# A change to a kernel

A Trainium2 kernel in Tile. Each change is traced through the code before it is run; then its result is given, and at the end why.

## The inputs

From the reference program:

~~~python
D_MODEL = 1024
BATCH = 1
SEQ = 1024
DEPTH = 2
GRID_W = 64
CTX_LEN = 256
N_EVEN = (DEPTH + 1) // 2
N_ODD = DEPTH // 2
DEEPNORM_ALPHA = (2 * DEPTH) ** 0.25
DEEPNORM_BETA = (8 * DEPTH) ** -0.25
LN_EPS = 1e-6
RMS_EPS = 1e-6
LRU_WIDTH = D_MODEL
LRU_HEADS = 16
LRU_HEAD_DIM = LRU_WIDTH // LRU_HEADS
CONV_W = 4
LRU_C = 8.0
FNET_GROUPS = 4
FNET_WIDTH = D_MODEL // 2
FNET_GROUP_DIM = FNET_WIDTH // FNET_GROUPS
MIX0_WIDTH = LRU_WIDTH + FNET_WIDTH
IN0_WIDTH = 2 * MIX0_WIDTH
MLA_HEADS = 16
Q_LORA = 256
KV_LORA = 128
QK_NOPE = 64
QK_ROPE = 32
V_DIM = 64
QK_DIM = QK_NOPE + QK_ROPE
MLA_WIDTH = MLA_HEADS * V_DIM
IN1_WIDTH = Q_LORA + KV_LORA + QK_ROPE + MLA_WIDTH
ROPE_PAIRS = QK_ROPE // 4
ROPE_THETA = 10000.0
ATTN_SCALE = QK_DIM ** -0.5
Q_BLOCK = 128
kernel_name = 'hybrid_rglru_fnet_mla_dit'
_drawn_inputs = setup_inputs
def setup_inputs(seed: int = 0) -> dict:
    key = jax.random.key(seed)
    keys = iter(jax.random.split(key, 40))
    def normal(shape, scale):
        return jax.random.normal(next(keys), shape, jnp.float32) * scale
    D = D_MODEL
    a0 = jax.random.uniform(next(keys), (N_EVEN, 2, LRU_WIDTH), jnp.float32, 0.9, 0.999)
    s = a0 ** (1.0 / LRU_C)
    lru_lambda = jnp.log(s) - jnp.log1p(-s)
    return {
        'x': normal((BATCH, SEQ, D), 1.0),
        'c': normal((BATCH, D), 1.0),
        'ctx': normal((BATCH, CTX_LEN, D), 1.0),
        'c_ctx': normal((D,), 1.0),
        'ada_w': normal((DEPTH, D, 3 * D), D ** -0.5),
        'ada_b': normal((DEPTH, 3 * D), 0.02),
        'ln_g': 1.0 + normal((DEPTH, D), 0.02),
        'ln_b': normal((DEPTH, D), 0.02),
        'w_in_rf': normal((N_EVEN, D, IN0_WIDTH), D ** -0.5),
        'conv_w': normal((N_EVEN, CONV_W, LRU_WIDTH), CONV_W ** -0.5),
        'conv_b': normal((N_EVEN, LRU_WIDTH), 0.02),
        'lru_gate_w': normal((N_EVEN, 2, 2, LRU_HEADS, LRU_HEAD_DIM, LRU_HEAD_DIM), LRU_HEAD_DIM ** -0.5),
        'lru_gate_b': normal((N_EVEN, 2, 2, LRU_WIDTH), 0.02),
        'lru_lambda': lru_lambda,
        'fnet_w': normal((N_EVEN, FNET_GROUPS, FNET_GROUP_DIM, FNET_GROUP_DIM), FNET_GROUP_DIM ** -0.5),
        'fnet_b': normal((N_EVEN, FNET_WIDTH), 0.02),
        'w_out_rf': normal((N_EVEN, MIX0_WIDTH, D), MIX0_WIDTH ** -0.5 * DEEPNORM_BETA),
        'w_in_mla': normal((N_ODD, D, IN1_WIDTH), D ** -0.5),
        'q_norm_g': 1.0 + normal((N_ODD, Q_LORA), 0.02),
        'kv_norm_g': 1.0 + normal((N_ODD, KV_LORA), 0.02),
        'w_uq': normal((N_ODD, Q_LORA, MLA_HEADS * QK_DIM), Q_LORA ** -0.5),
        'w_ukv': normal((N_ODD, KV_LORA, MLA_HEADS * (QK_NOPE + V_DIM)), KV_LORA ** -0.5),
        'w_out_mla': normal((N_ODD, MLA_WIDTH, D), MLA_WIDTH ** -0.5 * DEEPNORM_BETA),
    }
def setup_inputs(seed=0):
    import zlib
    import numpy as np
    out = dict(_drawn_inputs(seed))
    spreads = {}
    factors = {'lru_gate_b': 8.0, 'fnet_b': 8.0, 'q_norm_g': 8.0, 'kv_norm_g': 8.0}
    for name, (base, spread) in spreads.items():
        noise = np.random.default_rng([zlib.crc32(name.encode()), seed]).standard_normal(out[name].shape)
        drawn = base * np.exp(spread * noise) if base else spread * noise
        out[name] = jnp.asarray(drawn.astype(out[name].dtype))
    for name, factor in factors.items():
        out[name] = (out[name] * factor).astype(out[name].dtype)
    return out
~~~

## The kernel

This version passes the check below. Parts that the changes do not touch are left out, as marked.

~~~python
from contextlib import ExitStack
import numpy as np
import concourse.bass as bass
import concourse.tile as tile
from concourse import mybir
F32 = mybir.dt.float32
F32R = mybir.dt.float32r
AF = mybir.ActivationFunctionType
ALU = mybir.AluOpType
AX = mybir.AxisListType
PSUM = bass.MemoryType.PSUM
DRAM = bass.MemoryType.DRAM
P = 128
D = 1024
NC = 256
NL = 1024
T = NC + NL
KT = D // P
NT = T // P
H = 16
ALPHA = 4.0 ** 0.25
SCALE = 96.0 ** -0.5
LN_EPS = 1e-6
RMS_EPS = 1e-6
PB = 4
WA = 6
CH3 = ((0, 512), (512, 512), (1024, 256))
def _body(ctx, tc, ap, out, dbg=None):
    nc = tc.nc
    V, S, G, TE = nc.vector, nc.scalar, nc.gpsimd, nc.tensor
    dbg = dbg or {}
    def load(o, i):
        nc.sync.dma_start(out=o, in_=i)
    def f(x):
        return x.bitcast(F32)
    def pool(name, bufs=1, space=None, side=None):
        st = ExitStack()
        kw = {} if space is None else {"space": space}
        if side:
            kw["side"] = side
        p = st.enter_context(tc.tile_pool(name=name, bufs=bufs, reuse_waits="tile", **kw))
        return p, st.close
    def copy(eng, o, i):
        if eng is S:
            S.copy(out=o, in_=i)
        else:
            eng.tensor_copy(out=o, in_=i)
    def split(hi, lo, src, eh, el):
        copy(eh, hi, src)
        el.tensor_tensor(out=lo, in0=src, in1=f(hi), op=ALU.subtract)
    def mm3(o, lh, ll, rh, rl, start, stop):
        TE.matmul(o, lh, rh, start=start, stop=False)
        TE.matmul(o, lh, rl, start=False, stop=False)
        TE.matmul(o, ll, rh, start=False, stop=stop)
    const, const_c = pool("const")
    dram = ctx.enter_context(tc.tile_pool(name="dram", bufs=1, space=DRAM))
    ident = const.tile([P, P], F32, name="ident")
    load(ident, ap["ident"])
    vec = const.tile([P, ap["vec"].shape[1]], F32, name="vec")
# ... lines 60 to 65 left out
    def vv(n, i=0, w=1):
        return vec[:, off[n] + i : off[n] + i + w]
    lam = vv("lam", 0, 16)
    vpos = const.tile([P, 16], F32, name="vpos")
    vneg = const.tile([P, 16], F32, name="vneg")
    sp_p, sp_c = pool("sp")
    t0 = sp_p.tile([P, 16], F32, name="sp0")
    t1 = sp_p.tile([P, 16], F32, name="sp1")
    t2 = sp_p.tile([P, 16], F32, name="sp2")
    V.tensor_scalar(out=t0, in0=lam, scalar1=-1.0, scalar2=None, op0=ALU.mult)
    V.tensor_tensor(out=t1, in0=lam, in1=t0, op=ALU.min)
    S.activation(out=t1, in_=t1, func=AF.Exp)
    V.tensor_scalar(out=t2, in0=t1, scalar1=2.0, scalar2=None, op0=ALU.add)
    V.reciprocal(out=t2, in_=t2)
    V.tensor_tensor(out=t1, in0=t1, in1=t2, op=ALU.mult)
    V.tensor_tensor(out=t2, in0=t1, in1=t1, op=ALU.mult)
    NS = 8
    V.tensor_scalar(out=vneg, in0=t2, scalar1=2.0 / (2 * NS + 1), scalar2=2.0 / (2 * NS - 1), op0=ALU.mult, op1=ALU.add)
    for k in range(NS - 2, -1, -1):
        V.tensor_tensor(out=vneg, in0=vneg, in1=t2, op=ALU.mult)
        V.tensor_scalar(out=vneg, in0=vneg, scalar1=2.0 / (2 * k + 1), scalar2=None, op0=ALU.add)
    V.tensor_tensor(out=vneg, in0=vneg, in1=t1, op=ALU.mult)
    V.tensor_scalar(out=t0, in0=t0, scalar1=0.0, scalar2=None, op0=ALU.max)
    V.tensor_tensor(out=vpos, in0=vneg, in1=t0, op=ALU.add)
    V.tensor_scalar(out=vneg, in0=vpos, scalar1=-8.0, scalar2=None, op0=ALU.mult)
    V.tensor_scalar(out=vpos, in0=vpos, scalar1=8.0, scalar2=None, op0=ALU.mult)
    sp_c()
    cw = const.tile([P, 512], F32, name="cw")
    sw = const.tile([P, 512], F32, name="sw")
    z_ps, z_psc = pool("z_ps", 2, space=PSUM)
    g_ps, g_psc = pool("g_ps", 2, space=PSUM)
    def gtile(nm):
        return g_ps.tile([P, 512], F32, tag="g", name=nm)
    cond = const.tile([P, KT, 32], F32, name="cond")
    V.memset(cond, 0.0)
    cnd = const.tile([P, KT, 2], F32, name="cnd")
    load(cnd, ap["cond"])
    sgc = const.tile([P, KT, 2], F32, name="sgc")
    S.activation(out=sgc, in_=cnd, func=AF.Sigmoid)
    V.tensor_tensor(out=cond[:, :, 0:2], in0=cnd, in1=sgc, op=ALU.mult)
    mod = const.tile([P, 2, 2, 16], F32, name="mod")
    gate_dr = dram.tile([2, 2, D], F32, name="gate_dr")
    ut_p, ut_c = pool("ut", side="left")
    uh = [ut_p.tile([P, T], F32R, name=f"uh{k}") for k in range(KT)]
    ul = [ut_p.tile([P, T], F32R, name=f"ul{k}") for k in range(KT)]
    w_p, w_c = pool("w0", 2, side="left")
    ada_p, ada_c = pool("ada", side="right")
    def ada_mm(acc, w, kt, start, stop):
        for j in range(4):
            TE.matmul(acc[32 * j : 32 * j + 32, :], cond[:, kt, :], w[:, 512 * j : 512 * j + 512],
                      start=start, stop=stop, tile_position=(0, 32 * j))
    def ada_units(src, row, nm):
        us = []
        for kt in range(KT):
            def u(kt=kt):
                w = aw_p.tile([P, 2048], F32, tag="adaw", name=f"adaw{nm}{kt}")
                load(w, src[kt])
                acc = gtile(f"ada{nm}{kt}")
                ada_mm(acc, w, kt, True, True)
                if kt == 0:
                    V.tensor_copy(out=row, in_=acc)
                else:
                    V.tensor_tensor(out=row, in0=row, in1=acc, op=ALU.add)
            us.append(u)
        return us
    def ada_mod(l, row):
        tr = gtile(f"adatr{l}").rearrange("p (b c) -> p b c", b=4)
        for b in range(4):
            TE.transpose(tr[:, b, :], row[:, P * b : P * b + P], ident)
        bias = vv(f"adab{l}", 0, 16).rearrange("p (j b) -> p j b", b=4)
        for m in range(2):
            V.tensor_tensor(out=mod[:, l, m, :].rearrange("p (j b) -> p j b", b=4),
                            in0=tr.rearrange("p b (j r) -> p j b r", r=32)[:, :, :, m],
                            in1=bias, op=ALU.add)
        V.tensor_scalar(out=mod[:, l, :, 8:16], in0=mod[:, l, :, 8:16], scalar1=1.0, scalar2=None, op0=ALU.add)
    def ada_gate(row):
        gb = ada_p.tile([P, 512], F32, name="adagb")
        load(gb, ap["adab_g"])
        V.tensor_tensor(out=row, in0=row, in1=gb, op=ALU.add)
        for l in range(2):
            for hf in range(2):
                j = 2 * l + hf
                load(gate_dr[l][:, 512 * hf : 512 * hf + 512], row[32 * j : 32 * j + 2, :])
    a0_p, a0_c = pool("adaw0", 8, side="right")
    fw = a0_p.tile([P, 512], F32, bufs=1, name="fw")
    dft = [a0_p.tile([P, P], F32, bufs=1, name=n) for n in ("cosd", "sind")]
    def ada_part(h):
        acc = gtile(f"ada0{h}")
        for kt in range(KT):
            w = a0_p.tile([P, 512], F32, tag="adaw", name=f"adaw0{h}{kt}")
# ... lines 156 to 159 left out
        row = a0_p.tile([P, P], F32, tag="row", bufs=2, name=f"adarow0{h}")
        V.tensor_copy(out=row, in_=acc[:, 0:P])
        tr = gtile(f"adatr0{h}")
# ... lines 163 to 168 left out
        V.tensor_scalar(out=mod[:, 0, :, 8 + 2 * h : 10 + 2 * h], in0=mod[:, 0, :, 8 + 2 * h : 10 + 2 * h],
                        scalar1=1.0, scalar2=None, op0=ALU.add)
    xt_p, xt_c = pool("xt", 3, side="right")
    def u0(kt):
        x = xt_p.tile([P, T], F32, tag="xt", name=f"xt{kt}")
        load(x, ap["x_cm"][:, kt, :])
        for m, (a, b) in ((1, (0, NC)), (0, (NC, T))):
            V.tensor_scalar(out=x[:, a:b], in0=x[:, a:b], scalar1=mod[:, 0, m, 8 + kt : 9 + kt],
                            scalar2=mod[:, 0, m, kt : kt + 1], op0=ALU.mult, op1=ALU.add)
        split(uh[kt], ul[kt], x, S, V)
    def fold_dft():
        load(fw, ap["fw"])
        for d, n, o in zip(dft, ("cosd", "sind"), (cw, sw)):
            load(d, ap[n])
            ps = gtile(f"ps_{n}")
            TE.matmul(ps, d, fw, start=True, stop=True)
            S.copy(out=o, in_=ps)
    row1 = ada_p.tile([P, 512], F32, name="adarow1")
    rowg = ada_p.tile([P, 512], F32, name="adarowg")
    ada_work = ada_units(ap["ada_1"], row1, "m") + [lambda: ada_mod(1, row1)]
    ada_work += ada_units(ap["ada_g"], rowg, "g") + [lambda: ada_gate(rowg)]
    y_dr = dram.tile([12, P, T], F32, name="y_dr")
    def spread(work, n, i):
        return work[len(work) * i // n : len(work) * (i + 1) // n]
    def in0(m, work=()):
        wh, wl = ws.pop(m) if m in ws else w0_load(m)
        z = z_ps.tile([P, 1536], F32, tag="z", name=f"z{m}")
        for kt in range(KT):
            for wi, ui in ((wh, uh), (wh, ul), (wl, uh)):
                for a, n in CH3:
                    TE.matmul(z[:, a : a + n], wi[:, kt, :], ui[kt][:, a : a + n],
                              start=(kt == 0 and ui is uh and wi is wh),
                              stop=(kt == KT - 1 and wi is wl))
            for u in spread(work, KT, kt):
                u()
        return z
    def w0_load(m):
        w = w_p.tile([P, KT, P], F32, tag="w", name=f"w0_{m}")
        load(w, ap["w0"][m])
        wh = w_p.tile([P, KT, P], F32R, tag="wh", name=f"w0h_{m}")
        wl = w_p.tile([P, KT, P], F32R, tag="wl", name=f"w0l_{m}")
        split(wh, wl, w, V, G)
        return wh, wl
    ws = {}
    for h in range(4):
# ... lines 214 to 223 left out
    def silu_gate(m, p, work=()):
        z = in0(12 + m, work)
        sg = p.tile([P, T], F32, tag="sg", name=f"sg{m}")
        S.activation(out=sg, in_=z[:, :T], func=AF.Sigmoid)
        V.tensor_tensor(out=sg, in0=sg, in1=z[:, :T], op=ALU.mult)
        return sg
    def put(m, y):
        load(y_dr[m], y)
    lru, lru_c = pool("lru", side="right")
    def conv(j, work=()):
        z = in0(j, work)
        xc = lru.tile([P, T], F32, tag="xc", bufs=2, name=f"xc{j}")
        S.activation(out=xc, in_=z[:, :T], func=AF.Identity, scale=vv("convw", 4 * j + 1), bias=vv("convb", j))
        for k in (0, 2, 3):
            for s, e in ((0, NC), (NC, T)):
                lo, hi = max(s, s + 1 - k), min(e, e + 1 - k)
                V.scalar_tensor_tensor(out=xc[:, lo:hi], in0=z[:, lo + k - 1 : hi + k - 1],
                                       scalar=vv("convw", 4 * j + k), in1=xc[:, lo:hi], op0=ALU.mult, op1=ALU.add)
        gw = lru.tile([P, 4, P], F32, tag="gw", name=f"gw{j}")
        load(gw, ap["gw"][j])
        gh = lru.tile([P, 4, P], F32R, tag="gh", name=f"gh{j}")
        gl = lru.tile([P, 4, P], F32R, tag="gl", name=f"gl{j}")
        split(gh, gl, gw, V, G)
        xh = lru.tile([P, T], F32R, tag="xh", name=f"xh{j}")
        xl = lru.tile([P, T], F32R, tag="xl", name=f"xl{j}")
        split(xh, xl, xc, V, V)
        return xc, gh, gl, xh, xl
    def lt(nm):
        return lru.tile([P, T], F32, tag="lt", bufs=9, name=nm)
    def gate_units(j, c):
        xc, gh, gl, xh, xl = c
        gt = {}
        us = []
        for d in range(2):
            for g in range(2):
                for a, n in CH3:
                    def u(d=d, g=g, a=a, n=n):
                        if a == 0:
                            gt[d, g] = lt(f"gate{d}{g}_{j}")
                        ps = gtile(f"gps{j}{d}{g}{a}")
                        i = 2 * d + g
                        mm3(ps[:, :n], gh[:, i, :], gl[:, i, :], xh[:, a : a + n], xl[:, a : a + n], True, True)
                        S.activation(out=gt[d, g][:, a : a + n], in_=ps[:, :n], func=AF.Sigmoid, bias=vv("gateb", 4 * j + i))
                    us.append(u)
        return us, gt
    def lru_chain(j, xc, gt):
        hs = []
        th, aa = [], []
        for d in range(2):
            th.append(lt(f"th{d}_{j}"))
            S.activation(out=th[d], in_=gt[d, 0], func=AF.Tanh, scale=vpos[:, 8 * d + j : 8 * d + j + 1])
        for d in range(2):
            aa.append(lt(f"aa{d}_{j}"))
            S.activation(out=aa[d], in_=gt[d, 0], func=AF.Exp, scale=vneg[:, 8 * d + j : 8 * d + j + 1])
        for d in range(2):
            G.tensor_tensor(out=gt[d, 1], in0=gt[d, 1], in1=xc, op=ALU.mult)
        for d in range(2):
            S.activation(out=gt[d, 0], in_=aa[d], func=AF.Square)
            V.scalar_tensor_tensor(out=th[d], in0=gt[d, 0], scalar=1.0, in1=th[d], op0=ALU.add, op1=ALU.mult)
        for d in range(2):
            S.activation(out=th[d], in_=th[d], func=AF.Sqrt)
        for d in range(2):
            r, i, a, t = gt[d, 0], gt[d, 1], aa[d], th[d]
            V.tensor_tensor(out=i, in0=i, in1=t, op=ALU.mult)
            if d == 0:
                V.tensor_tensor_scan(out=r[:, 0:NC], data0=a[:, 0:NC], data1=i[:, 0:NC],
                                     initial=0.0, op0=ALU.mult, op1=ALU.add)
                V.tensor_tensor_scan(out=r[:, NC:T], data0=a[:, NC:T], data1=i[:, NC:T],
                                     initial=r[:, NC - 1 : NC], op0=ALU.mult, op1=ALU.add)
            else:
                c = slice(NC - 1, None, -1)
                l = slice(T - 1, NC - 1, -1)
                V.tensor_tensor_scan(out=r[:, c], data0=a[:, c], data1=i[:, c],
                                     initial=0.0, op0=ALU.mult, op1=ALU.add)
                V.tensor_tensor_scan(out=r[:, l], data0=a[:, l], data1=i[:, l],
                                     initial=r[:, 0:1], op0=ALU.mult, op1=ALU.add)
            hs.append(r)
        G.tensor_tensor(out=hs[0], in0=hs[0], in1=hs[1], op=ALU.add)
        if "hs" in dbg:
            load(dbg["hs"][j], hs[0])
        return hs[0]
    cv = conv(0)
    for j in range(8):
        us, gt = gate_units(j, cv)
        aw1 = spread(ada_work, 8, j)
        nxt = None
        if j + 1 < 8:
            nxt = conv(j + 1, us[:8] + aw1[:1] + us[8:])
            us = []
        if j + 1 < 8:
            h = lru_chain(j, cv[0], gt)
            sg = silu_gate(j, lru, aw1[1:])
        else:
            sg = silu_gate(j, lru, us + aw1)
            h = lru_chain(j, cv[0], gt)
        V.tensor_tensor(out=sg, in0=sg, in1=h, op=ALU.mult)
        put(j, sg)
        cv = nxt
    lru_c()
    aw_c()
# ... lines 324 to 326 left out
    fus = [ft_p.tile([P, T], F32, name=f"fu{i}") for i in range(2)]
    evs = ft_p.tile([P, 640], F32, name="ev")
    ods = ft_p.tile([P, 640], F32, name="od")
    fold = ft_p.tile([P, 4, 256], F32, name="fold")
    tabs = {}
    for n in ("cos_h", "cos_l", "sin_h", "sin_l"):
        t = ft_p.tile([P, 2, 2, 256], F32R, name=n)
        G.dma_start(out=t, in_=ap[n])
        tabs[n] = t
    tc_c = ft_p.tile([P, P], F32, name="cos_c")
    load(tc_c, ap["cos_c"])
    tc_s = ft_p.tile([P, P], F32, name="sin_c")
    load(tc_s, ap["sin_c"])
    alt = ft_p.tile([P, 256 + P], F32, name="alt")
    load(alt, ap["alt"])
    NLH, NCH = NL // 2, NC // 2
    def fourier(g, work=()):
        z = in0(8 + g, work)
        u, ev, od = fus[g % 2], evs, ods
        S.copy(out=u, in_=z[:, :T])
# ... lines 347 to 352 left out
        V.tensor_copy(out=ev[:, 0:1], in_=u[:, 0:1])
# ... lines 354 to 357 left out
        V.tensor_tensor(out=fold[:, 0, 0:1], in0=u[:, NC : NC + 1], in1=u[:, NC + NLH : NC + NLH + 1], op=ALU.add)
        V.tensor_tensor(out=fold[:, 1, 0:1], in0=u[:, NC : NC + 1], in1=u[:, NC + NLH : NC + NLH + 1], op=ALU.subtract)
        V.memset(fold[:, 2:4, 0:1], 0.0)
        mid = ft_p.tile([P, 4], F32, tag="mid", name=f"mid{g}")
        V.tensor_copy(out=mid[:, 0:1], in_=u[:, NCH : NCH + 1])
        V.tensor_copy(out=mid[:, 2:3], in_=ev[:, NCH + 256 : NCH + 257])
        for q, (s, n) in enumerate(((0, NC), (NC, NL))):
            pr = ft_p.tile([P, 2], F32, tag=f"pr{q}", name=f"pr{g}{q}")
# ... lines 366 to 368 left out
        fo = fo_p.tile([P, T], F32, tag=f"fo{g}", name=f"fo{g}")
        al = ft_p.tile([P, 256 + P], F32, tag="al", name=f"al{g}")
        oo = ft_p.tile([P, 256], F32, tag="oo", name=f"oo{g}")
        mo = ft_p.tile([P, 5], F32, tag="mo", name=f"mo{g}")
        cc = ft_p.tile([P, 2 * P], F32, tag="cc", name=f"cc{g}")
        hl = {}
        def channel(n, f0, wt):
            def run():
                aps = gtile(f"aps{g}{n}")
                for i in range(4):
                    TE.matmul(aps[:, P * i : P * i + P], fold[:, f0 + i // 2, P * (i % 2) : P * (i % 2) + P], wt, start=True, stop=True)
                hi = ft_p.tile([P, 512], F32R, tag=f"{n}h", name=f"{n}h{g}")
                lo = ft_p.tile([P, 512], F32R, tag=f"{n}l", name=f"{n}l{g}")
                split(hi, lo, aps, S, V)
                hl[n] = (hi, lo)
            return run
        def small():
            cps = gtile(f"cps{g}")
            TE.matmul(cps[:, 0:P], ev[:, 0:NCH], cg, start=True, stop=True)
            TE.matmul(cps[:, P : 2 * P], od[:, 0:NCH], sgm, start=True, stop=True)
            TE.matmul(cps[:, 2 * P : 2 * P + 4], cg, mid, start=True, stop=True)
            TE.matmul(cps[:, 2 * P + 4 : 2 * P + 5], sgm, od[:, NCH + 256 : NCH + 257], start=True, stop=True)
            V.tensor_copy(out=cc, in_=cps[:, 0 : 2 * P])
            V.tensor_copy(out=mo, in_=cps[:, 2 * P : 2 * P + 5])
            V.tensor_scalar(out=al[:, 0:256], in0=alt[:, 0:256], scalar1=mo[:, 2:3], scalar2=vv("fnetb", g), op0=ALU.mult, op1=ALU.add)
            V.tensor_scalar(out=al[:, 256:], in0=alt[:, 256:], scalar1=mo[:, 0:1], scalar2=vv("fnetb", g), op0=ALU.mult, op1=ALU.add)
            V.tensor_scalar(out=fo[:, NCH : NCH + 1], in0=mo[:, 1:2], scalar1=(NC * P) ** -0.5, scalar2=vv("fnetb", g), op0=ALU.mult, op1=ALU.add)
            V.tensor_scalar(out=fo[:, NC + NLH : NC + NLH + 1], in0=mo[:, 3:4], scalar1=(NL * P) ** -0.5, scalar2=vv("fnetb", g), op0=ALU.mult, op1=ALU.add)
        def ctx_out():
            pc = gtile(f"pc{g}")
            TE.matmul(pc[:, 0:P], cc[:, 0:P], tc_c, start=True, stop=True)
            TE.matmul(pc[:, P : 2 * P], cc[:, P : 2 * P], tc_s, start=True, stop=True)
            V.tensor_tensor(out=al[:, 256:], in0=al[:, 256:], in1=pc[:, 0:P], op=ALU.add)
            V.tensor_tensor(out=fo[:, 0:NCH], in0=al[:, 256:], in1=pc[:, P : 2 * P], op=ALU.subtract)
            V.tensor_tensor(out=fo[:, NC - 1 : NCH : -1], in0=al[:, 257:], in1=pc[:, P + 1 : 2 * P], op=ALU.add)
        def seq(n, tn, nm):
            o = gtile(f"{nm}{g}")
            hi, lo = hl[n]
            for e in range(2):
                for i in range(2):
                    c = slice(256 * e + P * i, 256 * e + P * i + P)
                    mm3(o[:, 256 * e : 256 * e + 256], hi[:, c], lo[:, c],
                        tabs[tn + "_h"][:, e, i, :], tabs[tn + "_l"][:, e, i, :], i == 0, i == 1)
            return o
        pes = {}
        def even():
            pes[0] = seq("a", "cos", "pe")
            V.tensor_tensor(out=al[:, 0:256], in0=al[:, 0:256], in1=pes[0][:, 0:256], op=ALU.add)
        def odd():
            pe, po = pes[0], seq("b", "sin", "po")
            V.tensor_tensor(out=fo[:, NC : NC + NLH : 2], in0=al[:, 0:256], in1=po[:, 0:256], op=ALU.subtract)
            V.tensor_tensor(out=fo[:, T - 2 : NC + NLH : -2], in0=al[:, 1:256], in1=po[:, 1:256], op=ALU.add)
            V.scalar_tensor_tensor(out=oo, in0=alt[:, 0:256], scalar=mo[:, 4:5], in1=po[:, 256:512], op0=ALU.mult, op1=ALU.add)
            V.scalar_tensor_tensor(out=fo[:, NC + 1 : NC + NLH : 2], in0=pe[:, 256:512], scalar=vv("fnetb", g), in1=oo,
                                   op0=ALU.add, op1=ALU.subtract)
            V.scalar_tensor_tensor(out=fo[:, T - 1 : NC + NLH : -2], in0=pe[:, 256:512], scalar=vv("fnetb", g), in1=oo,
                                   op0=ALU.add, op1=ALU.add)
            if "f" in dbg:
                load(dbg["f"][g], fo)
        nop = lambda: None
# ... lines 429 to 435 left out
    for g in range(4):
        sg = silu_gate(8 + g, fo_p, work)
        if g == 0:
            ft_c()
            wo_p, wo_c = pool("wo", 2, side="right")
            woh = [wo_p.tile([P, D], F32R, bufs=1, name=f"woh{k}") for k in range(WA)]
            wol = [wo_p.tile([P, D], F32R, bufs=1, name=f"wol{k}") for k in range(WA)]
            work = []
        V.tensor_tensor(out=sg, in0=sg, in1=fos[g], op=ALU.mult)
        (G if g > 1 else nc.sync).dma_start(out=y_dr[8 + g], in_=sg)
        def wo_load(k):
            r = w_p.tile([P, D], F32, tag="w", name=f"woraw{k}")
            load(r, ap["wo0"][:, k, :])
            split(woh[k], wol[k], r, S, V)
# ... lines 450 to 453 left out
    def y_load(t, p):
        yr = p.tile([P, 8, P], F32, tag="w" if p is w_p else "yr", name=f"yra{t}")
        load(yr, y_dr[0:8].rearrange("k p t -> p k t")[:, :, P * t : P * t + P])
        yh = wo_p.tile([P, 8, P], F32R, tag="yh", name=f"yha{t}")
        yl = wo_p.tile([P, 8, P], F32R, tag="yl", name=f"yla{t}")
        split(yh, yl, yr, S, G)
        ya[t] = (yh, yl)
# ... lines 461 to 468 left out
    nn = [n_p.tile([P, D], F32, name=f"n{t}") for t in range(NT)]
    raw_p, raw_c = pool("raw", 2, side="left")
    for k in range(WA, 12):
        r = raw_p.tile([P, D], F32, tag="raw", name=f"woraw{k}")
        load(r, ap["wo0"][:, k, :])
        woh.append(raw_p.tile([P, D], F32R, bufs=1, name=f"woh{k}"))
        wol.append(raw_p.tile([P, D], F32R, bufs=1, name=f"wol{k}"))
        split(woh[k], wol[k], r, S, V)
    gbc = [raw_p.tile([P, D], F32, bufs=1, name=f"gbc{m}") for m in range(2)]
    epsl = const.tile([P, 1], F32, name="epsl")
    V.memset(epsl, LN_EPS)
    y_ps, y_psc = pool("y_ps", 2, space=PSUM)
    n_dr = dram.tile([8, P, D], F32, name="n_dr")
    def layer_norm(h, o, p, nm):
        st = p.tile([P, 2, 6], F32, tag="st", name=f"st{nm}")
        for i in range(2):
            V.bn_stats(out=st[:, i, :], in_=h[:, 512 * i : 512 * i + 512])
        mv = p.tile([P, 2], F32, tag="mv", name=f"mv{nm}")
        V.bn_aggr(out=mv, in_=st.rearrange("p a b -> p (a b)"))
        rs = p.tile([P, 1], F32, tag="rs", name=f"rs{nm}")
        S.activation(out=rs, in_=mv[:, 1:2], func=AF.Sqrt, bias=epsl)
        V.reciprocal(out=rs, in_=rs)
        V.tensor_scalar(out=o, in0=h, scalar1=mv[:, 0:1], scalar2=rs, op0=ALU.subtract, op1=ALU.mult)
    for t in range(NT):
# ... lines 493 to 495 left out
        yr = raw_p.tile([P, 4, P], F32, tag="yrb", bufs=1, name=f"yrb{t}")
        load(yr, y_dr[8:12].rearrange("k p t -> p k t")[:, :, P * t : P * t + P])
        yh = raw_p.tile([P, 4, P], F32R, tag="yh", name=f"yhb{t}")
        yl = raw_p.tile([P, 4, P], F32R, tag="yl", name=f"ylb{t}")
        split(yh, yl, yr, S, G)
        yhs, yls = ya.pop(t)
        yh = [yhs[:, k, :] for k in range(8)] + [yh[:, k, :] for k in range(4)]
# ... lines 503 to 506 left out
        x = raw_p.tile([P, D], F32, tag="xr", name=f"xr{t}")
        load(x, ap["x_tm"][t])
        ps = y_ps.tile([P, D], F32, tag="y", name=f"y{t}")
        for k in range(12):
            for a, b in ((yh, woh), (yh, wol), (yl, woh)):
                for hf in range(2):
                    TE.matmul(ps[:, 512 * hf : 512 * hf + 512], a[k], b[k][:, 512 * hf : 512 * hf + 512],
                              start=(k == 0 and a is yh and b is woh), stop=(k == 11 and a is yl))
        h = raw_p.tile([P, D], F32, tag="h", bufs=1, name=f"h{t}")
        V.tensor_tensor(out=h, in0=gbc[m], in1=ps, op=ALU.mult)
        V.scalar_tensor_tensor(out=h, in0=x, scalar=ALPHA, in1=h, op0=ALU.mult, op1=ALU.add)
# ... lines 518 to 523 left out
    f1 = const.tile([P, 2, 2, 8], F32, name="f1")
    for m in range(2):
        V.tensor_tensor(out=f1[:, m, 0, :], in0=vv("lng", 0, 8), in1=mod[:, 1, m, 8:16], op=ALU.mult)
        V.tensor_tensor(out=f1[:, m, 1, :], in0=vv("lnb", 0, 8), in1=mod[:, 1, m, 8:16], op=ALU.mult)
        V.tensor_tensor(out=f1[:, m, 1, :], in0=f1[:, m, 1, :], in1=mod[:, 1, m, 0:8], op=ALU.add)
    sg_dr = dram.tile([8, P, NL], F32, name="sg_dr")
    o_dr = dram.tile([8, P, NL], F32, name="o_dr")
    lat_p, lat_c = pool("lat", side="right")
    qnh = [lat_p.tile([P, NL], F32R, name=f"qnh{k}") for k in range(2)]
    qnl = [lat_p.tile([P, NL], F32R, name=f"qnl{k}") for k in range(2)]
    kvh = lat_p.tile([P, T], F32R, name="kvh")
    kvl = lat_p.tile([P, T], F32R, name="kvl")
    u1_p, u1_c = pool("u1", side="right")
    kr_t = u1_p.tile([96, T], F32, name="kr_t")
    u1h = [u1_p.tile([P, NL], F32R, name=f"u1h{k}") for k in range(KT)]
    u1l = [u1_p.tile([P, NL], F32R, name=f"u1l{k}") for k in range(KT)]
    ub_p, ub_c = pool("ub", 4, side="right")
    def ub(nm):
        return ub_p.tile([P, 1024], F32R, tag="ub", name=nm)
    uchs = [ub(f"uch{i}").rearrange("p (k t) -> p k t", k=4) for i in range(2)]
    ucls = [ub(f"ucl{i}").rearrange("p (k t) -> p k t", k=4) for i in range(2)]
    uch = [uchs[k // 4][:, k % 4, :] for k in range(KT)]
    ucl = [ucls[k // 4][:, k % 4, :] for k in range(KT)]
    wgs = {}
    def wg_load(m, el):
        w = ub_p.tile([P, KT, P], F32, tag="wg", bufs=1, name=f"wg{m}")
        load(w, ap["w1g"][m])
        wh = ub(f"wgh{m}").rearrange("p (k c) -> p k c", k=KT)
        wl = ub(f"wgl{m}").rearrange("p (k c) -> p k c", k=KT)
        split(wh, wl, w, V, el)
        wgs[m] = (wh, wl)
    e_p, e_c = pool("e", 2, side="right")
    w1h = e_p.tile([P, KT, 416], F32R, bufs=1, name="w1h")
    w1l = e_p.tile([P, KT, 416], F32R, bufs=1, name="w1l")
    for k in range(KT):
        w1 = e_p.tile([P, 416], F32, tag="w1", bufs=4, name=f"w1_{k}")
        load(w1, ap["w1s"][:, k, :])
        split(w1h[:, k, :], w1l[:, k, :], w1, S if k % 2 else V, V if k % 2 else G)
    rope_c = e_p.tile([P, 8, 32], F32, bufs=1, name="rope_c")
    rope_s = e_p.tile([P, 8, 32], F32, bufs=1, name="rope_s")
    load(rope_c, ap["ropec_tm"])
    load(rope_s, ap["ropes_tm"])
    e_ps, e_psc = pool("e_ps", 2, space=PSUM)
    epsr = const.tile([P, 1], F32, name="epsr")
    V.memset(epsr, RMS_EPS)
    def u1_group(t0, nt):
        m = 1 if t0 < 2 else 0
        for k in range(KT):
            ps = e_ps.tile([P, 512], F32, tag="tr", bufs=3, name=f"tr{t0}{k}")
            n = P * nt
            for i in range(nt):
                TE.transpose(ps[:, P * i : P * i + P], nn[t0 + i][:, P * k : P * k + P], ident)
            tmp = e_p.tile([P, 512], F32, tag="u1f", bufs=3, name=f"u1f{t0}{k}")
            S.activation(out=tmp[:, :n], in_=ps[:, :n], func=AF.Identity,
                         scale=f1[:, m, 0, k : k + 1], bias=f1[:, m, 1, k : k + 1])
            if m:
                split(uch[k], ucl[k], tmp[:, :n], V, G)
            else:
                c = slice(P * (t0 - 2), P * (t0 - 2) + n)
                split(u1h[k][:, c], u1l[k][:, c], tmp[:, :n], V, G if k % 2 else V)
    qks = {}
    def in1(t):
        ps = e_ps.tile([P, 512], F32, tag="in1", name=f"in1_{t}")
        c0 = 0 if t >= 2 else 256 - 32
        for k in range(KT):
            if t < 2:
                a, b, tk = uch[k], ucl[k], slice(P * t, P * t + P)
            else:
                a, b, tk = u1h[k], u1l[k], slice(P * (t - 2), P * (t - 2) + P)
            mm3(ps[:, c0:416], a[:, tk], b[:, tk], w1h[:, k, c0:], w1l[:, k, c0:], k == 0, k == KT - 1)
        qk = e_p.tile([P, 416], F32, tag="qk", name=f"qk{t}")
        st = e_p.tile([P, 2, 6], F32, tag="st", name=f"rst{t}")
        mv = e_p.tile([P, 2, 2], F32, tag="mv", name=f"rmv{t}")
        rs = e_p.tile([P, 2], F32, tag="rs", name=f"rrs{t}")
        parts = ((0, 0, 256), (1, 256, 384)) if t >= 2 else ((1, 256, 384),)
        for i, a, b in parts:
            V.bn_stats(out=st[:, i, :], in_=ps[:, a:b])
            V.bn_aggr(out=mv[:, i, :], in_=st[:, i, :])
            V.scalar_tensor_tensor(out=rs[:, i : i + 1], in0=mv[:, i, 0:1], scalar=mv[:, i, 0:1], in1=mv[:, i, 1:2],
                                   op0=ALU.mult, op1=ALU.add)
        i0 = parts[0][0]
        S.activation(out=rs[:, i0:2], in_=rs[:, i0:2], func=AF.Sqrt, bias=epsr)
        V.reciprocal(out=rs[:, i0:2], in_=rs[:, i0:2])
        for i, a, b in parts:
            V.tensor_scalar(out=qk[:, a:b], in0=ps[:, a:b], scalar1=rs[:, i : i + 1], scalar2=None, op0=ALU.mult)
        if t < 2:
            V.tensor_copy(out=qk[:, 384:416], in_=ps[:, 384:416])
        else:
            kr = e_p.tile([P, 32], F32, tag="kr", name=f"kr{t}")
            V.tensor_copy(out=kr, in_=ps[:, 384:416])
            t1 = e_p.tile([P, 32], F32, tag="krt", name=f"krt{t}")
            k4 = kr.rearrange("p (a h r) -> p a h r", a=2, h=2)
            t4 = t1.rearrange("p (a h r) -> p a h r", a=2, h=2)
            s4 = rope_s[:, t - 2, :].rearrange("p (a h r) -> p a h r", a=2, h=2)
            for hf in range(2):
                G.tensor_tensor(out=t4[:, :, hf, :], in0=k4[:, :, 1 - hf, :], in1=s4[:, :, hf, :], op=ALU.mult)
            G.tensor_tensor(out=kr, in0=kr, in1=rope_c[:, t - 2, :], op=ALU.mult)
            G.tensor_tensor(out=qk[:, 384:416], in0=kr, in1=t1, op=ALU.add)
        qks[t] = qk
    def trq(t):
        qk = qks.pop(t)
        pt = e_ps.tile([P, 512], F32, tag="trq", name=f"trq{t}")
        tk = slice(P * t, P * t + P)
        if t >= 2:
            tl = slice(P * (t - 2), P * (t - 2) + P)
            for i in range(2):
                TE.transpose(pt[:, P * i : P * i + P], qk[:, P * i : P * i + P], ident)
        TE.transpose(pt[:, 256:384], qk[:, 256:384], ident)
        TE.transpose(pt[0:96, 384:512], qk[:, 320:416], ident)
        if t >= 2:
            for i in range(2):
                split(qnh[i][:, tl], qnl[i][:, tl], pt[:, P * i : P * i + P], S, V)
        split(kvh[:, tk], kvl[:, tk], pt[:, 256:384], S, V)
        S.copy(out=kr_t[64:96, tk], in_=pt[64:96, 384:512])
    u1_group(0, 2)
    u1_group(2, 4)
    for t in range(NT):
        if t == 4:
            u1_group(6, 4)
        if t == 6:
            wg_load(0, G)
# ... lines 645 to 650 left out
    e_psc()
    s_ps, s_psc = pool("s_ps", 4, space=PSUM)
    m_ps, m_psc = pool("m_ps", 2, space=PSUM)
    Qh, Ql, Kh, Kl = {}, {}, {}, {}
    def slots(p, i0):
        for i in (i0, i0 + 1):
            Qh[i] = p.tile([97, NL], F32R, name=f"Qh{i}")
            Ql[i] = p.tile([96, NL], F32R, name=f"Ql{i}")
            Kh[i] = p.tile([97, T], F32R, name=f"Kh{i}")
            Kl[i] = p.tile([96, T], F32R, name=f"Kl{i}")
            if i == 0:
                for t in range(NT):
                    G.tensor_copy(out=Kh[0][96:97, P * t : P * t + P], in_=one)
                S.copy(out=Kh[0][64:96, :], in_=kr_t[64:96, :])
                V.tensor_tensor(out=Kl[0][64:96, :], in0=kr_t[64:96, :], in1=f(Kh[0])[64:96, :], op=ALU.subtract)
            else:
                e = G if i == 1 else V
                e.tensor_copy(out=Kh[i][64:97, :], in_=f(Kh[0])[64:97, :])
                e.tensor_copy(out=Kl[i][64:96, :], in_=f(Kl[0])[64:96, :])
    pr_p, pr_c = pool("prep", side="left")
    one = pr_p.tile([1, P], F32, name="one")
    V.memset(one, 1.0)
    vt = {0: pr_p.tile([P, NT, 256], F32, name="v_even")}
# ... lines 674 to 676 left out
    def prep_quad(q):
        w = pr_p.tile([P, 2, 3, P], F32, tag="wq", name=f"wq{q}")
        load(w, ap["wq"][q])
        wh = pr_p.tile([P, 2, 3, P], F32R, tag="wqh", name=f"wqh{q}")
        wl = pr_p.tile([P, 2, 3, P], F32R, tag="wql", name=f"wql{q}")
        u = pr_p.tile([P, 512], F32, tag="wk", name=f"wk{q}")
        load(u, ap["wkv"][q])
        kh = pr_p.tile([P, 512], F32R, tag="wkh", name=f"wkh{q}")
        kl = pr_p.tile([P, 512], F32R, tag="wkl", name=f"wkl{q}")
        roth = pr_p.tile([P, NL], F32R, tag="roth", name=f"roth{q}")
        rotl = pr_p.tile([P, NL], F32R, tag="rotl", name=f"rotl{q}")
        quad[q] = [wh, wl, kh, kl, roth, rotl, None]
        def weights():
            for k in range(2):
                V.tensor_scalar(out=w[:, k, :, :], in0=w[:, k, :, :], scalar1=vv("qng", k), scalar2=None, op0=ALU.mult)
            split(wh, wl, w, V, G)
            V.tensor_scalar(out=u, in0=u, scalar1=vv("kvng"), scalar2=None, op0=ALU.mult)
            split(kh, kl, u, V, G)
        st = {}
        def ra(hf):
            def run():
                c = slice(512 * hf, 512 * hf + 512)
                pa = m_ps.tile([P, 512], F32, tag="m", name=f"pra{q}{hf}")
                for k in range(2):
                    mm3(pa, wh[:, k, 2, :], wl[:, k, 2, :], qnh[k][:, c], qnl[k][:, c], k == 0, k == 1)
                rc = pr_p.tile([P, 512], F32, tag="rc", name=f"rc{q}{hf}")
                load(rc, ap["ropec_cm"][:, c])
                rs = pr_p.tile([P, 512], F32, tag="rs", name=f"rs{q}{hf}")
                load(rs, ap["ropes_cm"][:, c])
                st[hf] = pr_p.tile([P, 512], F32, tag="rot", name=f"rot{q}{hf}")
# ... lines 707 to 713 left out
    def prep_v(q):
        kh, kl = quad[q][2:4]
        def run(t):
            def r():
                quad[q][6] = vt[q % 2]
                pv = m_ps.tile([P, 512], F32, tag="m", name=f"pv{q}{t}")
                for i in range(2):
                    c = slice(P * (t + i), P * (t + i) + P)
                    mm3(pv[:, 256 * i : 256 * i + 256], kvh[:, c], kvl[:, c], kh[:, 256:512], kl[:, 256:512], True, True)
                S.copy(out=quad[q][6][:, t : t + 2, :].rearrange("p a b -> p (a b)"), in_=pv)
            return r
        return [(run(t), 0.8) for t in range(0, NT, 2)]
    def prep_pair(p):
        q, i = divmod(p, 2)
        wh, wl, kh, kl, roth, rotl, v = quad[q]
        sl = [2 * (p % 2), 2 * (p % 2) + 1]
        def qn(hf):
            def run():
                c = slice(512 * hf, 512 * hf + 512)
                pq = m_ps.tile([P, 512], F32, tag="m", name=f"pq{p}{hf}")
                for k in range(2):
                    mm3(pq, wh[:, k, i, :], wl[:, k, i, :], qnh[k][:, c], qnl[k][:, c], k == 0, k == 1)
                for a in range(2):
                    split(Qh[sl[a]][0:64, c], Ql[sl[a]][0:64, c], pq[64 * a : 64 * a + 64, :], S, V)
            return run
        def qr():
            for a in range(2):
                g = slice(64 * i + 32 * a, 64 * i + 32 * a + 32)
                V.tensor_copy(out=Qh[sl[a]][64:96, :], in_=f(roth)[g, :])
                V.tensor_copy(out=Ql[sl[a]][64:96, :], in_=f(rotl)[g, :])
        def kn(a0, n):
            def run():
                pk = m_ps.tile([P, 512], F32, tag="m", name=f"pk{p}{a0}")
                mm3(pk[:, :n], kh[:, P * i : P * i + P], kl[:, P * i : P * i + P], kvh[:, a0 : a0 + n], kvl[:, a0 : a0 + n], True, True)
                for a in range(2):
                    split(Kh[sl[a]][0:64, a0 : a0 + n], Kl[sl[a]][0:64, a0 : a0 + n], pk[64 * a : 64 * a + 64, :n], S, V)
            return run
        return [(kn(a0, n), 1.3) for a0, n in CH3] + [(qn(0), 1.5), (qr, 2.2), (qn(1), 1.5)]
    def max_pass(p):
        nm = pr_p.tile([P, 2, 8], F32, tag="nm", bufs=2, name=f"nm{p}")
        def unit(a, t):
            def run():
                s = 2 * (p % 2) + a
                m3 = pr_p.tile([P, 3], F32, tag="m3", bufs=3, name=f"m3{p}{a}{t}")
                for i, (a0, n) in enumerate(CH3):
                    ps = m_ps.tile([P, 512], F32, tag="m", name=f"mx{p}{a}{t}{i}")
                    TE.matmul(ps[:, :n], Qh[s][0:96, P * t : P * t + P], Kh[s][0:96, a0 : a0 + n], start=True, stop=True)
                    V.tensor_reduce(out=m3[:, i : i + 1], in_=ps[:, :n], axis=AX.X, op=ALU.max)
                V.tensor_reduce(out=nm[:, a, t : t + 1], in_=m3, axis=AX.X, op=ALU.max)
            return run
        def rows():
            pt = m_ps.tile([P, 512], F32, tag="m", name=f"mt{p}")
            TE.transpose(pt[0:16, 0:P], nm.rearrange("p a t -> p (a t)"), ident)
            row = pr_p.tile([16, P], F32R, tag="mrow", name=f"mrow{p}")
            V.tensor_scalar(out=row, in0=pt[0:16, 0:P], scalar1=-1.0, scalar2=None, op0=ALU.mult)
            for a in range(2):
                s = 2 * (p % 2) + a
                G.dma_start(out=Qh[s][96:97, :], in_=row[8 * a : 8 * a + 8, :])
        return [(unit(a, t), 2.0) for t in range(8) for a in range(2)] + [(rows, 0.5)]
    wait = [(lambda: None, 0.0)] * 4
    work = prep_quad(0)
    work = work[:1] + wait + work[1:] + prep_pair(0) + max_pass(0) + prep_v(0)
    step = 0
    for m in range(8):
        if m + 1 < 8:
            wg_load(m + 1, G)
        wh, wl = wgs.pop(m)
        for q in range(2):
            ps = s_ps.tile([P, 512], F32, tag="s", name=f"in1g{m}{q}")
            c = slice(512 * q, 512 * q + 512)
            for k in range(KT):
                mm3(ps, wh[:, k, :], wl[:, k, :], u1h[k][:, c], u1l[k][:, c], k == 0, k == KT - 1)
                for u, _ in spread(work, 128, step):
                    u()
                step += 1
            sg = eg_p.tile([P, 512], F32, tag="sg1", name=f"sg1_{m}{q}")
            S.activation(out=sg, in_=ps, func=AF.Sigmoid)
            V.tensor_tensor(out=sg, in0=sg, in1=ps, op=ALU.mult)
            load(sg_dr[m][:, c], sg)
    eg_c()
    ub_c()
    u1_c()
    at, at_c = pool("at", side="right")
    o_ps, o_psc = pool("o_ps", 1, space=PSUM)
    slots(at, 2)
    ones = at.tile([P, 64], F32, name="ones")
    V.memset(ones, 1.0)
    def attend(p, hf, kt, st):
# ... lines 802 to 804 left out
        if kt == 0:
            st["sg"] = at.tile([P, 512], F32, tag="sgt", bufs=2, name=f"sgt{p}{hf}")
            load(st["sg"], sg_dr[p][:, c])
            st["o"] = o_ps.tile([P, 512], F32, tag="o", name=f"po{p}{hf}")
            st["ra"] = [at.tile([P, 512], F32, tag=f"ra{a}", bufs=2, name=f"ra{p}{hf}{a}") for a in range(2)]
            st["e"] = []
        es = []
        for a in range(2):
            s = 2 * (p % 2) + a
            ps = s_ps.tile([P, 512], F32, tag="s", name=f"s{p}{hf}{kt}{a}")
# ... lines 815 to 817 left out
            e = at.tile([P, 512], F32, tag=f"p{a}", bufs=PB, name=f"p{p}{hf}{kt}{a}")
            S.activation(out=e, in_=ps, func=AF.Exp, scale=SCALE)
            es.append(e)
            if kt:
                ra = st["ra"][a]
                G.tensor_tensor(out=ra, in0=st["e"][0][a] if kt == 1 else ra, in1=e, op=ALU.add)
        st["e"].append(es)
        def pv(k):
            for a in range(2):
                TE.matmul(st["o"][64 * a : 64 * a + 64, :], quad[q][6][:, k, 128 * i + 64 * a : 128 * i + 64 * a + 64],
                          st["e"][k][a], start=(k == 0), stop=(k == NT - 1), tile_position=(0, 64 * a))
        if kt:
            pv(kt - 1)
        if kt == NT - 1:
            pv(kt)
            st["osb"] = at.tile([P, 512], F32, tag="osb", bufs=2, name=f"osb{p}{hf}")
            S.copy(out=st["osb"], in_=st["o"])
    def finish(p, hf, st):
        c = slice(512 * hf, 512 * hf + 512)
        def rows():
            st["rp"] = o_ps.tile([P, 512], F32, tag="r", name=f"rp{p}{hf}")
            for a in range(2):
                TE.matmul(st["rp"][64 * a : 64 * a + 64, :], ones, st["ra"][a], start=True, stop=True, tile_position=(0, 64 * a))
            st["ri"] = at.tile([P, 512], F32, tag="ri", name=f"ri{p}{hf}")
            V.tensor_tensor(out=st["sg"], in0=st["sg"], in1=st["osb"], op=ALU.mult)
        def piece(b):
            def run():
                d = slice(P * b, P * b + P)
                V.reciprocal(out=st["ri"][:, d], in_=st["rp"][:, d])
            return run
        def last():
            V.tensor_tensor(out=st["sg"], in0=st["ri"], in1=st["sg"], op=ALU.mult)
            load(o_dr[p][:, c], st["sg"])
        return [rows] + [piece(b) for b in range(4)] + [last]
    vt[1] = at.tile([P, NT, 256], F32, name="v_odd")
    tail = []
    for p in range(8):
# ... lines 855 to 867 left out
        else:
            pr_c()
            f1_p, f1_c = pool("fin1", 2, side="left")
            w1o = [f1_p.tile([P, D], F32R, bufs=1, name=f"w1oh{k}") for k in range(8)]
            w1p = [f1_p.tile([P, D], F32R, bufs=1, name=f"w1ol{k}") for k in range(8)]
            g1 = at.tile([P, D], F32, name="g1bc")
            def wo1_load(k):
                def run():
                    if k == 0:
                        load(g1, gate_dr[1][0:1, :].to_broadcast([P, D]))
                    r = f1_p.tile([P, D], F32, tag="raw", name=f"w1oraw{k}")
                    load(r, ap["wo1"][:, k, :])
                    V.tensor_tensor(out=r, in0=r, in1=g1, op=ALU.mult)
                    split(w1o[k], w1p[k], r, V, V)
                return run
            for k in range(8):
# ... lines 884 to 886 left out
        for hf in range(2):
# ... lines 888 to 903 left out
    ln1 = fp.tile([P, 2, D], F32, bufs=1, name="ln1")
    ln0 = fp.tile([P, 2, D], F32, bufs=1, name="ln0")
    f_ps, f_psc = pool("f_ps", 3, space=PSUM)
    for t in range(8):
        orw = f1_p.tile([P, 8, P], F32, tag="raw", name=f"orw{t}")
        load(orw, o_dr.rearrange("k p t -> p k t")[:, :, P * t : P * t + P])
        op = f1_p if t == 0 else fp
        oh = op.tile([P, 8, P], F32R, tag="oh", bufs=1 if t == 0 else 2, name=f"oh{t}")
        ol = op.tile([P, 8, P], F32R, tag="ol", bufs=1 if t == 0 else 2, name=f"ol{t}")
        split(oh, ol, orw, S, V)
        x = fp.tile([P, D], F32, tag="hres", name=f"hres{t}")
# ... lines 915 to 917 left out
        G.tensor_tensor(out=x, in0=x, in1=ln0[:, 0, :], op=ALU.mult)
        G.tensor_tensor(out=x, in0=x, in1=ln0[:, 1, :], op=ALU.add)
        if t == 0:
            load(ln1, ap["lnw1"].to_broadcast([P, 2, D]))
        ps = f_ps.tile([P, D], F32, tag="y", name=f"yf{t}")
        h = fp.tile([P, D], F32, tag="h", name=f"hf{t}")
        st = fp.tile([P, 2, 6], F32, tag="st", name=f"stb{t}")
# ... lines 925 to 934 left out
        mv = fp.tile([P, 2], F32, tag="mv", name=f"mvb{t}")
        V.bn_aggr(out=mv, in_=st.rearrange("p a b -> p (a b)"))
        rs = fp.tile([P, 1], F32, tag="rs", name=f"rsb{t}")
        S.activation(out=rs, in_=mv[:, 1:2], func=AF.Sqrt, bias=epsl)
        V.reciprocal(out=rs, in_=rs)
        for hf in range(2):
# ... lines 941 to 949 left out
VEC = (("lam", 16), ("adab0", 16), ("adab1", 16), ("convw", 32), ("convb", 8), ("gateb", 32), ("fnetb", 4),
       ("lng", 8), ("lnb", 8), ("qng", 2), ("kvng", 1))
def _round12(x):
    b = np.ascontiguousarray(x, np.float32).view(np.uint32).astype(np.uint64)
    b = (b + 0x7FF + ((b >> 12) & 1)) & 0xFFFFF000
    return b.astype(np.uint32).view(np.float32)
def _constants():
# ... lines 957 to 960 left out
    def seq(n):
        i = np.arange(n // 2)
        ph = 2 * np.pi * ((i[:, None] * i[None, :]) % n) / n
        s = (n * P) ** -0.5
        return np.cos(ph) * s, np.sin(ph) * s
# ... lines 966 to 973 left out
    c["alt"] = np.tile(alt.astype(np.float32), (P, 1))
# ... lines 975 to 982 left out
    c["ropec_cm"] = np.ascontiguousarray(np.tile(rc.T, (4, 1)))
    c["ropes_cm"] = np.ascontiguousarray(np.tile(rs.T, (4, 1)))
# ... lines 985 to 988 left out
    def cm(v):
        return np.asarray(v).reshape(-1, P).T
# ... lines 991 to 1034 left out
def kernel(**inputs):
# ... lines 1036 to 1040 left out
    for n, v in arrays.items():
        feed[f"in_{n}"] = v
        aps[n] = nc.dram_tensor(f"in_{n}", v.shape, mybir.dt.from_np(v.dtype), kind="ExternalInput").ap()
    out = nc.dram_tensor("out_0", (1, NL, D), F32, kind="ExternalOutput").ap()
# ... lines 1045 to 1049 left out
~~~

## The check

Each version is built for the chip and then run in the instruction-level simulator with its race detector on. The run must end, and the outputs must be finite and agree with the reference within bounds. A version can fail by a data race, a semaphore race, a deadlock, NaN or inf, wrong values, a read of memory that it has not written, or a refusal by the build. The simulator fills memory that was never written with NaN and refuses most reads of bytes that still belong to an earlier tile. Tile gives a tile its slot at its first write; tiles of one tag take their slots in the order in which the code first writes them, while other ready work may be reordered; a deadlock over slots is found when the kernel is built. The race detector takes semaphore waits and drains, with what follows from them, as order. Queue order serves between TensorE's matmuls and transposes, except in the row-tile case below; on another engine it does not order a compute instruction's write after an earlier compute instruction's read, whatever the distance. It also counts as data races, when nothing orders them, two engines on one PSUM bank and 32-partition quadrant, reads included; two matmuls from different row tiles of one tiling mode into one bank and quadrant; and two Pool instructions in which different Q7 cores both read or both write the same 16 partitions, the cores being counted from each operand's start partition. A wait on an engine's compute instruction covers its earlier compute instructions. Most reads of SBUF or PSUM bytes last written under another tensor's name are refused, padding included.

## Change 1, to the kernel above

~~~diff
--- before.py
+++ after.py
@@ -24,6 +24,8 @@
 RMS_EPS = 1e-6
 PB = 4
 WA = 6
+MB = 3
+SB = 4
 CH3 = ((0, 512), (512, 512), (1024, 256))
 def _body(ctx, tc, ap, out, dbg=None):
     nc = tc.nc
@@ -221,9 +223,10 @@
     xt_c()
     a0_c()
     aw_p, aw_c = pool("adaw", 1, side="right")
+    lru = None
     def silu_gate(m, p, work=()):
         z = in0(12 + m, work)
-        sg = p.tile([P, T], F32, tag="sg", name=f"sg{m}")
+        sg = p.tile([P, T], F32, tag="sg", bufs=2 if p is lru else 1, name=f"sg{m}")
         S.activation(out=sg, in_=z[:, :T], func=AF.Sigmoid)
         V.tensor_tensor(out=sg, in0=sg, in1=z[:, :T], op=ALU.mult)
         return sg
@@ -302,19 +305,20 @@
         if "hs" in dbg:
             load(dbg["hs"][j], hs[0])
         return hs[0]
+    aw1 = spread(ada_work, 8, 0)
     cv = conv(0)
+    sg0 = silu_gate(0, lru, aw1[:1])
+    nop = lambda: None
     for j in range(8):
         us, gt = gate_units(j, cv)
-        aw1 = spread(ada_work, 8, j)
-        nxt = None
-        if j + 1 < 8:
-            nxt = conv(j + 1, us[:8] + aw1[:1] + us[8:])
-            us = []
-        if j + 1 < 8:
+        a1 = spread(ada_work, 8, j) if j else aw1[1:]
+        if j < 7:
+            pad = [nop] * 8 if j == 1 else []
+            nxt = conv(j + 1, pad + us[:8] + a1[:1] + us[8:])
             h = lru_chain(j, cv[0], gt)
-            sg = silu_gate(j, lru, aw1[1:])
+            sg = silu_gate(j, lru, a1[1:]) if j else sg0
         else:
-            sg = silu_gate(j, lru, us + aw1)
+            sg = silu_gate(j, lru, us + a1)
             h = lru_chain(j, cv[0], gt)
         V.tensor_tensor(out=sg, in0=sg, in1=h, op=ALU.mult)
         put(j, sg)
@@ -545,12 +549,12 @@
     uch = [uchs[k // 4][:, k % 4, :] for k in range(KT)]
     ucl = [ucls[k // 4][:, k % 4, :] for k in range(KT)]
     wgs = {}
-    def wg_load(m, el):
+    def wg_load(m, eh, el):
         w = ub_p.tile([P, KT, P], F32, tag="wg", bufs=1, name=f"wg{m}")
         load(w, ap["w1g"][m])
         wh = ub(f"wgh{m}").rearrange("p (k c) -> p k c", k=KT)
         wl = ub(f"wgl{m}").rearrange("p (k c) -> p k c", k=KT)
-        split(wh, wl, w, V, el)
+        split(wh, wl, w, eh, el)
         wgs[m] = (wh, wl)
     e_p, e_c = pool("e", 2, side="right")
     w1h = e_p.tile([P, KT, 416], F32R, bufs=1, name="w1h")
@@ -564,12 +568,13 @@
     load(rope_c, ap["ropec_tm"])
     load(rope_s, ap["ropes_tm"])
     e_ps, e_psc = pool("e_ps", 2, space=PSUM)
+    t_ps, t_psc = pool("t_ps", 4, space=PSUM)
     epsr = const.tile([P, 1], F32, name="epsr")
     V.memset(epsr, RMS_EPS)
     def u1_group(t0, nt):
         m = 1 if t0 < 2 else 0
         for k in range(KT):
-            ps = e_ps.tile([P, 512], F32, tag="tr", bufs=3, name=f"tr{t0}{k}")
+            ps = t_ps.tile([P, 512], F32, tag="tr", name=f"tr{t0}{k}")
             n = P * nt
             for i in range(nt):
                 TE.transpose(ps[:, P * i : P * i + P], nn[t0 + i][:, P * k : P * k + P], ident)
@@ -577,7 +582,7 @@
             S.activation(out=tmp[:, :n], in_=ps[:, :n], func=AF.Identity,
                          scale=f1[:, m, 0, k : k + 1], bias=f1[:, m, 1, k : k + 1])
             if m:
-                split(uch[k], ucl[k], tmp[:, :n], V, G)
+                split(uch[k], ucl[k], tmp[:, :n], V, V)
             else:
                 c = slice(P * (t0 - 2), P * (t0 - 2) + n)
                 split(u1h[k][:, c], u1l[k][:, c], tmp[:, :n], V, G if k % 2 else V)
@@ -641,16 +646,17 @@
         if t == 4:
             u1_group(6, 4)
         if t == 6:
-            wg_load(0, G)
+            wg_load(0, G, G)
         in1(t)
         if t:
             trq(t - 1)
     trq(NT - 1)
     e_c()
     n_c()
+    t_psc()
     e_psc()
-    s_ps, s_psc = pool("s_ps", 4, space=PSUM)
-    m_ps, m_psc = pool("m_ps", 2, space=PSUM)
+    s_ps, s_psc = pool("s_ps", SB, space=PSUM)
+    m_ps, m_psc = pool("m_ps", MB, space=PSUM)
     Qh, Ql, Kh, Kl = {}, {}, {}, {}
     def slots(p, i0):
         for i in (i0, i0 + 1):
@@ -776,7 +782,7 @@
     step = 0
     for m in range(8):
         if m + 1 < 8:
-            wg_load(m + 1, G)
+            wg_load(m + 1, G if m == 0 else S, G)
         wh, wl = wgs.pop(m)
         for q in range(2):
             ps = s_ps.tile([P, 512], F32, tag="s", name=f"in1g{m}{q}")
@@ -835,7 +841,7 @@
     def finish(p, hf, st):
         c = slice(512 * hf, 512 * hf + 512)
         def rows():
-            st["rp"] = o_ps.tile([P, 512], F32, tag="r", name=f"rp{p}{hf}")
+            st["rp"] = m_ps.tile([P, 512], F32, tag="m", name=f"rp{p}{hf}")
             for a in range(2):
                 TE.matmul(st["rp"][64 * a : 64 * a + 64, :], ones, st["ra"][a], start=True, stop=True, tile_position=(0, 64 * a))
             st["ri"] = at.tile([P, 512], F32, tag="ri", name=f"ri{p}{hf}")
~~~

### Trace

1. The hunks, in order.
- a. Constants `MB = 3`, `SB = 4`.
- b. `lru = None`; tag "sg" gets 2 slots in `lru` and 1 in `fo_p`.
- c. `sg0 = silu_gate(0, lru, aw1[:1])` moves before the loop. The work lists change, and `pad` adds 8 nops at j == 1. This touches tags "z", "g", "lt", "sg", "xc", "xh", "xl", "gw", "gh", "gl", "adaw", "w", "wh", "wl".
- d. `wg_load` takes the engine of the hi copy as an argument.
- e. New PSUM pool `t_ps` with 4 slots, holding tag "tr".
- f. The lo half of `uch/ucl` moves from G to V.
- g. `wg_load(0, G, G)`; `t_psc()` closes before `e_psc()`; `m_ps` grows to 3 slots.
- h. The hi copy of `wg` 1 goes to G, of 2..7 to S.
- i. `rp` moves from `o_ps` tag "r" to `m_ps` tag "m".

2. Hunk b. `silu_gate` reads `lru` at call time, after `lru, lru_c = pool("lru", ...)` rebinds it, so the loop calls give bufs 2. In the Fourier part `p` is `fo_p`, so bufs is 1. The growth is one [128, 1280] fp32 slot, 5120 bytes per partition.

3. Does the extra 5120 bytes fit in the LRU phase? Per partition:
- `ut`: 16 × 5120 = 81920.
- `w_p`: 3 tags × 2 × 4096 = 24576.
- `ada`: `row1`, `rowg`, `adagb` = 6144.
- `adaw`: 8192.
- `lru`: xc 10240, gw/gh/gl 6144, xh/xl 10240, lt 9 × 5120 = 46080, sg 10240; together 82944.
- `const`: ident 512, cw/sw 4096, cond 1024, vec 143 × 4 = 572, vpos/vneg 128, cnd/sgc 128, mod 256, and later epsl 4, f1 128, epsr 4; together 6852 before padding.

The sum is 81920 + 24576 + 6144 + 8192 + 82944 + 6852 = 210628. The Trainium skill, page "SBUF — State Buffer", gives about 208 KiB usable. That leaves about 2,200 bytes, which padding of the small `const` tiles reduces by some tens. It fits on the printed lines. Lines 60 to 65 and 214 to 223 are partly left out and may allocate more.

4. Hunk c, work lists. `ada_work` has 8 + 1 + 8 + 1 = 18 items.
- `spread(.., 8, 0)` is items 0:2. Item 0 goes to `sg0`. Item 1 is `a1` at j = 0 and goes into `conv(1)`; `a1[1:]` is empty.
- j = 1 takes 2:4, j = 3 takes 6:9, j = 7 takes 15:18.

Every item runs once and in order. So `V.tensor_copy(out=row, in_=acc)` (kt 0) precedes the adds, and `ada_mod(1, row1)` (item 8) follows item 7. At j = 7 the stale `cv = nxt` is never used.

5. Slots of "z" (2 slots, 3 banks each, plus 2 "g" banks = 8). The old order was z0, z1, z12, z2. The new order is z0, z12, z1, z2, z13, z3.
- z1 needs the slot of z0. Its readers are the `xc` activation and the `scalar_tensor_tensor` lines of `conv(0)`, all traced earlier.
- z2 needs z12's slot, freed by the Sigmoid and the multiply of `sg0`.
- z13 needs z1's slot, freed by `conv(1)`.

Every release rests on earlier instructions.

6. Slots of "sg". `sg0` takes slot A and lives until `put(0, sg)` at the end of j = 0. `sg1` is first written in j = 1, after that, so two slots are enough.

7. Slots of "lt" (9). Trip 0 takes four gate tiles in `conv(1)`, then th × 2 and aa × 2: 8 tiles, one free. All but `hs[0]` are released inside `lru_chain(0)`, and `hs[0]` at the multiply `sg * h`. In trip 1, gate00_1 takes the ninth slot and gate01_1 needs a release from chain 0. Does chain 0 wait on anything of trip 1? Its inputs are `gt`, `xc0`, `vpos` and `vneg`, all from earlier code, so it does not. TensorE can stall on a "g" slot until chain 0 releases "lt" tiles; the padded list (21 items, with kt 0..2 covering items 0:7, all nops) only delays that stall. The 12 gate units and item 2 run at kt 3..7, before `lru_chain(1)` reads `gt`.

8. Single-slot tags. `xh2`, `xl2`, `gh2` and `gl2` wait for the gate matmuls of j = 1, which are traced inside `in0(2)`. `xc2` waits for `xc0`, last read by `G.tensor_tensor(out=gt[d, 1], in0=gt[d, 1], in1=xc)` in chain 0, which comes earlier. The keys pre-filled in `ws` are in lines left out. Weight 0 is consumed by `conv(0)` first, so `w0_load(12)` finds a "wh" slot held by an earlier-traced reader, provided at most one other weight is prefetched.

9. Hunk e, PSUM in the `e` phase. Before: tr 3 + in1 2 + trq 2 = 7 banks. Now: 4 + 2 + 2 = 8 banks. The Trainium skill, page "PSUM — Partial Sum Buffer", gives 8 banks per partition, so `y_ps` (4 banks) and the `z`/`g` pools must be closed. The old 7 banks already required that closure in the left-out lines. `t_psc()` precedes `e_psc()`, in stack order.

10. Attention phase. Before: s 4 + m 2 + o 1 + r 1 = 8. Now: 4 + 3 + 1 = 8, since tag "r" is gone. `f_ps` comes after closures that are left out and is unchanged.

11. Hunks d, f, g, h, engines.
- `w` is SBUF, so `G.tensor_copy` is legal; G already writes F32R in `slots` and as `el`.
- With G then G, the subtract reads `f(hi)` on the partitions each core wrote. All operands start at partition 0 with 128 partitions, so core k handles 16k..16k+15 throughout, and Tile tracks the read-after-write.
- `S.copy` to F32R appears already in `split(uh[kt], ul[kt], x, S, V)`.
- `split(uch[k], ..., V, V)` has both inputs at partition 0, so there is no quadrant mismatch.
- "ub" has 4 slots: `wgh0` waits for `uch0`, read last by `in1(1)`, which is earlier than t = 6.

12. Hunk i. `rp` is written by two column-tile matmuls into partitions 0:64 and 64:128, each with `start=True`; they use separate quadrants. It is read by four `V.reciprocal` pieces on one engine. It holds one of 3 "m" slots from `rows` to `piece(3)`, which leaves 2 for prep and max tiles. Can a cycle form? Each other "m" tile is written and fully read within its own unit, and those readers do not depend on `ri`. The pieces depend only on `rp` and on "ri", which the previous `last` frees. If slots were handed out strictly in rotation, the third tile after `rp` would wait for `piece(3)`. The pieces need nothing later, so the scheduler can place them first. The interleaving lines (855 to 903) and part of `prep_quad` are left out. The final `tail` needs `m_ps` still open, and that closure is also unseen.

13. Weighing. No race or unwritten read follows from the printed lines, and the arithmetic is unchanged. The remaining risks are, first, SBUF space, at 210628 of about 212,800 bytes plus padding, and then a slot deadlock on "m". The riskiest new access is `rp` in `m_ps`. It is closed by `MB = 3` and by `V.reciprocal(out=st["ri"][:, d], in_=st["rp"][:, d])` depending only on earlier work. The forecast is a pass.

Verdict before the run: it passes the check (chance of passing: 70 in 100).

### Result

The version passed the check.

## Why change 1 passed

A near version read memory that it had not written, or went out of bounds:

~~~text
RuntimeError: Attempt to read data for sbuf tensor adarow1_151 (id: 38) accessed memory that's uninitialized
~~~

From that version to this one:

~~~diff
--- before.py
+++ after.py
@@ -308,9 +308,9 @@
     aw1 = spread(ada_work, 8, 0)
     cv = conv(0)
-    sg0 = silu_gate(0, lru, aw1[1:])
+    sg0 = silu_gate(0, lru, aw1[:1])
     nop = lambda: None
     for j in range(8):
         us, gt = gate_units(j, cv)
-        a1 = spread(ada_work, 8, j) if j else aw1[:1]
+        a1 = spread(ada_work, 8, j) if j else aw1[1:]
         if j < 7:
             pad = [nop] * 8 if j == 1 else []
~~~

The most fragile place is the order of the `ada_work` units, whose first two items go to two calls, `conv(1)` and `silu_gate(0, ...)`, that the change now traces in the opposite order. `spread(ada_work, 8, 0)` is items 0:2 of 18, the units for kt 0 and kt 1 of `row1`. The rule comes from the code: only `if kt == 0: V.tensor_copy(out=row, in_=acc)` first writes `row1`. Every later unit runs `V.tensor_tensor(out=row, in0=row, in1=acc, op=ALU.add)`, which reads it. Tile draws dependencies in traced order, so the kt 0 unit must be traced first.

`sg0 = silu_gate(0, lru, aw1[:1])` keeps that order. Item 0 is traced before the loop, and `aw1[1:]` sends item 1 into `conv(1)` at j = 0.

The near version swaps the two slices. `silu_gate(0, lru, aw1[1:])` traces the kt 1 add first, and its `in0=row` reads `adarow1` before any write. This matches the message: "adarow1_151 (id: 38) accessed memory that's uninitialized". The message names the tile but not the instruction; in the printed code the kt 1 add is the only reader of `row1` traced before the kt 0 copy. On a chip (not run), the later kt 0 copy would also overwrite the row and drop the kt 1 term from `mod[:, 1]`. The pass is a simulator result only.

The trace in hindsight. Step 4 decided it: "Every item runs once and in order", with the kt 0 copy ahead of the adds. Step 13 ranked SBUF space and `rp` as riskiest, while the near version broke at step 4's ordering. The build and run settle the SBUF doubt of step 3 (210628 of about 212,800 bytes before padding) and the slot deadlock on "m" raised in step 12. Steps 3, 8, 9, 10 and 12 rested on left-out lines: further allocations, the keys prefetched in `ws`, the pool closures, and the interleaving of `finish`.

To carry over. When a list of deferred units is re-split across calls, list which item each call traces and in what order. Confirm that the unit that first writes an accumulator tile is traced before every unit that reads it.
